# A change to a kernel

A Trainium2 kernel in raw Bass. Each change is traced through the code before it is run; then its result is given, and at the end why.

## The inputs

From the reference program:

~~~python
D_MODEL = 1024
BATCH = 1
SEQ = 256
DEPTH = 2
DEC_BATCH = 8
DEC_SEQ = 1
PAST_LEN = 2048
PAGE_SIZE = 128
N_A = DEPTH // 2
N_B = DEPTH - N_A
PLE_DIM = 256
CONV_W = 31
N_HEADS = 16
QK_NOPE = 64
QK_ROPE = 32
V_HEAD = 64
Q_LORA = 384
KV_LORA = 256
ROPE_THETA = 10000.0
SCALE = 1.0 / math.sqrt(QK_NOPE + QK_ROPE)
N_GROUPS = 4
EXPERTS_PER_GROUP = 8
N_EXPERTS = N_GROUPS * EXPERTS_PER_GROUP
TOP_K = 2
EXPERT_FF = 512
MOE_BLOCK = 128
Q_BLOCK = 128
EPS = 1e-6
kernel_name = 'yoco_conformer_mla_hmoe_step'
~~~

The reference program's inputs, by name, type and shape:

~~~text
x_prompt: float32 [1, 256, 1024]
x_sample: float32 [8, 1, 1024]
cache_conv: float32 [1, 8, 30, 1024]
cache_latent: float32 [160, 128, 256]
cache_kpe: float32 [160, 128, 32]
page_table: int32 [8, 16]
p_prompt: float32 [2, 1, 256, 256]
p_sample: float32 [2, 8, 1, 256]
g_mix: float32 [2, 1024]
g_ffn: float32 [2, 1024]
g_ple: float32 [2, 1024]
g_final: float32 [1024]
conv_w_in: float32 [1, 1024, 2048]
conv_b_in: float32 [1, 2048]
conv_w_dw: float32 [1, 31, 1024]
conv_b_dw: float32 [1, 1024]
conv_ln_g: float32 [1, 1024]
conv_ln_b: float32 [1, 1024]
conv_w_out: float32 [1, 1024, 1024]
conv_b_out: float32 [1, 1024]
g_kv_in: float32 [1024]
w_dkv: float32 [1024, 256]
g_kv_lat: float32 [256]
w_kr: float32 [1024, 32]
w_uk: float32 [256, 16, 64]
w_uv: float32 [256, 16, 64]
w_dq: float32 [1, 1024, 384]
g_q_lat: float32 [1, 384]
w_uq: float32 [1, 384, 1536]
w_o: float32 [1, 1024, 1024]
w_group: float32 [2, 1024, 4]
b_group: float32 [2, 4]
w_inner: float32 [2, 1024, 4, 8]
b_inner: float32 [2, 4, 8]
w_exp_gate: float32 [2, 32, 1024, 512]
w_exp_up: float32 [2, 32, 1024, 512]
w_exp_down: float32 [2, 32, 512, 1024]
w_ple_gate: float32 [2, 1024, 1024]
b_ple_gate: float32 [2, 1024]
w_ple_proj: float32 [2, 256, 1024]
~~~

## The kernel

This version passes the check below. Parts that the changes do not touch are left out, as marked.

~~~python
from contextlib import ExitStack
import concourse.bass as bass
from concourse import mybir
import math
import numpy as np
F32 = mybir.dt.float32
BF16 = mybir.dt.bfloat16
I32 = mybir.dt.int32
U32 = mybir.dt.uint32
ALU = mybir.AluOpType
ACT = mybir.ActivationFunctionType
AX = mybir.AxisListType
P = 128
D = 1024
DC = D // P
SEQ = 256
NB = 8
T = SEQ + NB
# ... lines 19 to 23 left out
CTX = CW - 1
H = 16
NOPE, ROPE, VH = 64, 32, 64
QL, KL = 384, 256
QC, KC = QL // P, KL // P
# ... lines 29 to 36 left out
SLOT = 32
# ... lines 38 to 41 left out
WIDE = OCT * SLOT
# ... lines 43 to 75 left out
VEC = {"g_mix": 0, "g_ffn": 16, "g_ple": 32, "g_final": 48, "b_in": 56, "b_dw": 72, "ln_g": 80, "ln_b": 88,
       "b_out": 96, "g_kv_in": 104, "b_ple": 112, "g_lat": 128, "g_q": 128 + KC}
NVEC = 128 + KC + QC
def constants():
# ... lines 80 to 89 left out
    half = ROPE // 2
# ... lines 91 to 113 left out
        self.sem = ctx.enter_context(nc.semaphore(name))
        self.base = 0
    def at(self, n):
        return self.base + n
    def ended(self, n):
        self.base += n
def setup_state(nc, ctx):
    s = Names()
    def sb(name, shape, dt=F32):
# ... lines 123 to 126 left out
    s.ones = sb("ones", [P, P])
# ... lines 128 to 134 left out
    s.rstd = sb("rstd", [P, T])
# ... lines 136 to 139 left out
    s.ps = ctx.enter_context(nc.psum_tensor("ps", [P, 8, 512], F32))
# ... lines 141 to 148 left out
    s.sums = Count(ctx, nc, "sums")
# ... lines 150 to 162 left out
    s.g_half = Count(ctx, nc, "g_half")
# ... lines 164 to 179 left out
    s.proj_mm = Count(ctx, nc, "proj_mm")
    s.proj_out = Count(ctx, nc, "proj_out")
    s.proj_act = Count(ctx, nc, "proj_act")
# ... lines 183 to 194 left out
    s.summed = Count(ctx, nc, "summed")
# ... lines 196 to 201 left out
    s.gained = Count(ctx, nc, "gained")
    s.squared = Count(ctx, nc, "squared")
    s.scaled = Count(ctx, nc, "scaled")
# ... lines 205 to 211 left out
    s.normed = Count(ctx, nc, "normed")
    s.prepared = Count(ctx, nc, "prepared")
# ... lines 214 to 234 left out
    for layer in range(2):
# ... lines 236 to 242 left out
        ov.g_half, ov.g_ready = sem("ov_g_half", layer), sem("ov_g_ready", layer)
# ... lines 244 to 254 left out
def chained(engine, count):
    made = [0]
    def link(instruction):
        made[0] += 1
        instruction.then_inc(count.sem, 1)
        engine.wait_ge(count.sem, count.at(made[0]))
    link.made = made
    return link
def turn(pe, s, g, pieces, banks=4):
    if g >= banks:
        sem = (s.turned_out_dve, s.turned_out_act)[g % 2]
        pe.wait_ge(sem.sem, (g - banks) // 2 + 1)
    for src, at in pieces:
# ... lines 268 to 272 left out
def turned_copy(nc, engine, s, g, copies, banks=4, on_act=None):
    on_act = g % 2 == 1 if on_act is None else on_act
    engine.wait_ge(s.turned.sem, g + 1)
    bank = s.ps[:, 8 - banks + g % banks, :]
# ... lines 277 to 282 left out
def cols_of(m, n, at=0):
# ... lines 284 to 292 left out
def rms_norm(nc, s, src, dst, gain, sq, rstd=None, chunks=DC, bank=3):
    n = Names()
    rstd = s.rstd if rstd is None else rstd
    squares_act, squares_dve, sums_at = s.squares_act.at(0), s.squares_dve.at(0), s.sums.at(1)
    rooted, inverted, normed = s.rooted.at(1), s.inverted.at(1), s.normed.at(1)
# ... lines 298 to 310 left out
    def sums(pe):
# ... lines 312 to 329 left out
    n.squares_on_act, n.squares_on_dve, n.sums, n.root_on_act, n.apply = \
        squares_on_act, squares_on_dve, sums, root_on_act, apply
    n.inverted = inverted
    n.ready = lambda c: normed + c
    return n
def conv_stage(nc, s, io, ctxT):
    with ExitStack() as ctx:
# ... lines 337 to 358 left out
        raw = acc
        squares = z[:, :, CTX:CTX + T]
# ... lines 361 to 376 left out
        for half in range(2):
# ... lines 378 to 393 left out
        with nc.Block() as block:
# ... lines 395 to 587 left out
            def _(pool):
                G_ = nc.gpsimd
                for half in (s.turned_out_dve, s.turned_out_act):
                    pool.wait_ge(half.sem, (g1 + len(side) + (half is s.turned_out_dve)) // 2)
                ctx4 = ctxT[:].rearrange("p c (b k) -> p c b k", k=CTX)
                G_.tensor_tensor(ctx4, ctx4, s.taps[:, :, 0:CTX].rearrange("p c (a k) -> p c a k", a=1)
                                 .broadcast_to([P, DC, NB, CTX]), ALU.mult).then_inc(s.ctx_tapped.sem, 1)
                pool.wait_ge(s.small_in.sem, s.small_in.at(128))
                for i in range(2):
                    a = VEC["g_ffn"] + DC * i
                    G_.tensor_tensor(s.router[:, i], s.router[:, i], s.vec[:, a:a + DC]
                                     .rearrange("p (k a) -> p k a", a=1).broadcast_to([P, DC, G + E]), ALU.mult)\
                        .then_inc(s.router_ready.sem, 1)
            @block.vector
            def _(dve):
# ... lines 603 to 647 left out
                for c in range(1, DC):
                    half = (s.squares_act, s.squares_dve)[c % 2]
# ... lines 650 to 717 left out
        for half in range(2):
# ... lines 719 to 775 left out
        project_residual(nc, s, 0, z[:, :, 0:T], w_out, s.uT, DC, bias=VEC["b_out"], before=mean_and_squares,
                         ready=lambda pe, k: pe.wait_ge(s.silued.sem, s.silued.at(k + 1)),
                         on_act=silu, on_dve=centre_and_norm, on_sync=stores)
# ... lines 779 to 787 left out
def project_residual(nc, s, layer, squares, w, xT, kc, bias=None, before=None, ready=None, on_act=None, on_dve=None,
                     on_sync=None):
# ... lines 790 to 793 left out
        def _(act):
            if on_act is not None:
                on_act(act)
            nc.scalar.activation(squares[:, DC - 1, 0:1], s.eps[:], ACT.Sqrt)
            for c in range(DC - 1):
                act.wait_ge(s.proj_out.sem, s.proj_out.at(c + 1))
                nc.scalar.activation(squares[:, c, :], s.hT[:, c, :], ACT.Square).then_inc(s.squared.sem, 1)
        @block.tensor
        def _(pe):
            if before is not None:
                before(pe)
            for m in range(DC):
                if m >= 2:
                    pe.wait_ge(s.proj_out.sem, s.proj_out.at(m - 1))
                for k in range(kc):
                    if ready is not None and m == 0:
                        ready(pe, k)
                    last = pe.matmul(s.ps[:, m % 2, 0:T], w[:, k, m * P:(m + 1) * P], xT[:, k, :],
                                     start=(k == 0), stop=(k == kc - 1))
                last.then_inc(s.proj_mm.sem, 1)
                if m:
                    pe.wait_ge(s.proj_out.sem, s.proj_out.at(m))
                    routed(pe, s, layer, m - 1)
        @block.vector
        def _(dve):
            if on_dve is not None:
                on_dve(dve)
            for m in range(DC):
                dve.wait_ge(s.proj_mm.sem, s.proj_mm.at(m + 1))
                if bias is None:
                    add = nc.vector.tensor_tensor(s.hT[:, m, :], s.ps[:, m % 2, 0:T], s.hT[:, m, :], ALU.add)
                else:
                    add = nc.vector.scalar_tensor_tensor(out=s.hT[:, m, :], in0=s.ps[:, m % 2, 0:T],
                                                         scalar=s.vec[:, bias + m:bias + m + 1], in1=s.hT[:, m, :],
                                                         op0=ALU.add, op1=ALU.add)
                add.then_inc(s.proj_out.sem, 1)
                if m >= 2:
                    dve.wait_ge(s.squared.sem, s.squared.at(m))
                    if m > 2:
                        dve.wait_ge(s.summed.sem, s.summed.at(m - 2))
                    nc.vector.tensor_tensor(s.rstd[:], s.rstd[:] if m > 2 else squares[:, 0, :], squares[:, m - 1, :],
                                            ALU.add).then_inc(s.summed.sem, 1)
# ... lines 836 to 864 left out
def expert_up(pe, s, up, xT, bank, ready=None):
# ... lines 866 to 879 left out
def route_stage(nc, s, io, layer, m):
    with ExitStack() as ctx:
        def sb(name, shape, dt=F32):
# ... lines 883 to 933 left out
        with nc.Block() as block:
            @block.sync
            def _(sp):
                first_up(sp, s, io, layer, 2)
                sp.wait_ge(s.up_done.sem, s.up_done.at(1))
                first_up(sp, s, io, layer, UPS)
            @block.tensor
            def _(pe):
# ... lines 942 to 966 left out
                on_dve, on_act = (g0 + len(groups) + 1) // 2, (g0 + len(groups)) // 2
# ... lines 968 to 979 left out
            def _(act):
# ... lines 981 to 994 left out
                def gained(out, src, gain):
# ... lines 996 to 999 left out
            def _(dve):
# ... lines 1001 to 1007 left out
                V.tensor_copy(counting[:, 1, :], col(s, "before"))
# ... lines 1009 to 1087 left out
                rest = select(nc, s, m.sel[:, :, P + SLOT:WIDE], early_rel, 0, P + SLOT)
# ... lines 1089 to 1153 left out
def select(nc, s, sel, rel, at, first=0):
# ... lines 1155 to 1173 left out
def dispatched(pe, s, m, f, bank, at=0):
    for c in (2 * f, 2 * f + 1):
        for t, (_, rows) in enumerate(TILES):
# ... lines 1177 to 1180 left out
    for t, (_, rows) in enumerate(TILES):
# ... lines 1182 to 1186 left out
def dispatch_copy(copy, s, layer, xT, f, bank, at=0):
# ... lines 1188 to 1195 left out
def experts_stage(nc, s, io, layer, m, block):
    with ExitStack() as ctx:
# ... lines 1198 to 1229 left out
        def on_pool(n):
# ... lines 1231 to 1238 left out
        def blocks_of(engine, n, block, quad_begins=None, quad_ends=None, after=None):
# ... lines 1240 to 1261 left out
        def _(pool):
            for p in range(DOWNS, CUT - 1):
                down_on(pool, p)
# ... lines 1265 to 1307 left out
        def _(pe):
# ... lines 1309 to 1392 left out
            for e, p in enumerate(ORDER):
# ... lines 1394 to 1403 left out
                else:
                    if e == FIRST[p]:
                        pe.wait_ge(s.up_in[p % UPS].sem, up_at(p))
                    ready = (lambda k: pe.wait_ge(s.xs_out.sem, s.xs_out.at(k // 2 + 1))) if e == 1 else None
# ... lines 1408 to 1436 left out
        def _(act):
            def gained(out, src, gain):
# ... lines 1439 to 1469 left out
            def projected(c):
                act.wait_ge(s.ple_mm.sem, s.ple_mm.at(c + 1))
                nc.scalar.copy(m.proj[:, c, :], s.ps[:, 5, 0:T]).then_inc(s.ple_out.sem, 1)
# ... lines 1473 to 1498 left out
            for n, c in enumerate(strip_order):
                act.wait_ge(s.added.sem, s.added.at(DC * quads + n + 1))
                gain = VEC["g_ple"] + DC * layer + c
                nc.scalar.activation(s.uT[:, c, :], s.hT[:, c, :], ACT.Copy, scale=s.vec[:, gain:gain + 1])\
                    .then_inc(s.gained.sem, 1)
        @block.vector
        def _(dve):
# ... lines 1506 to 1510 left out
            def choose(i):
                dve.wait_ge(s.xs_mm.sem, s.xs_mm.at(i * pairs))
                halves = select(nc, s, m.sel[:, :, :], m.rel, i * TOPK * 3)
                next(halves).then_inc(s.sel_half.sem, 1)
                dve.wait_ge(s.sel_half.sem, s.sel_half.at(i))
                next(halves).then_inc(s.sel_ready.sem, 1)
# ... lines 1517 to 1526 left out
            def gained(out, src, gain):
                return V.tensor_scalar(out, src, gain, None, ALU.mult)
            def weigh_more(b):
                halves = weigh(nc, m, P, more_share, col(s, "over_of")[:, b:b + 1])
                next(halves).then_inc(ov.g_half, 1)
                dve.wait_ge(ov.g_half, b + 1)
                next(halves).then_inc(ov.g_ready, 1)
            def more(q):
                g, j = group_of(TURNS + q)
                if j == 0:
# ... lines 1537 to 1542 left out
                    next(halves).then_inc(ov.sel_half, 1)
                    dve.wait_ge(ov.sel_half, b + 1)
                    next(halves).then_inc(ov.sel_ready, 1)
                    for f in range(pairs):
                        dve.wait_ge(ov.xs_mm, b * pairs + f + 1)
                        dispatch_copy(gained, s, layer, xsT[1], f, 5).then_inc(ov.xs_out, 1)
# ... lines 1549 to 1563 left out
            def weighed(out, slots, n):
                halves = weigh(nc, m, P, out, slots)
                next(halves).then_inc(s.g_half.sem, 1)
                dve.wait_ge(s.g_half.sem, s.g_half.at(n + 1))
                next(halves).then_inc(s.g_ready.sem, 1)
# ... lines 1569 to 1655 left out
        m.gained = [(c, s.gained.at(n + 1)) for n, c in enumerate(strip_order)]
        m.ups_done = s.up_done.at(0)
        s.gained.ended(DC)
        s.placed.ended(1)
        s.dve.ended(s.n_link)
# ... lines 1661 to 1667 stand in the diff
        m = Names()
        m.gates, m.row = sb("gates", [P, TOPK, 3]), sb("row", [P, TOPK, 3])
        m.over = sb("over", [1, 1 + MAX_OVER], I32)
        m.turns, m.turns_f = sb("turns", [P, 1], I32), sb("turns_f", [P, 1])
# ... lines 1672 to 1678 left out
        at = 0
        def part(*shape, rows=P):
# ... lines 1681 to 1684 left out
            names = "abc"[:len(shape)]
            if len(shape) == 1:
                return flat
            return flat.rearrange(f"p ({' '.join(names)}) -> p {' '.join(names)}", **dict(zip(names[1:], shape[1:])))
# ... lines 1689 to 1692 left out
        m.slot, m.beyond, m.shift = part(2, 3), part(2, 3), part(2, 3)
        m.cmp, m.later, m.owner = part(E, 8), part(MAX_OVER, E, rows=1), part(MAX_OVER, rows=1)
        route_stage(nc, s, io, layer, m)
        m.proj = m.u_rows[:, :, :].rearrange("p i d -> p (i d)")[:, 0:DC * T].rearrange("p (c t) -> p c t", c=DC)
# ... lines 1697 to 1702 stand in the diff
def load_ple_gate(sp, s, io, layer):
    w, src = ple_weights(s)[0], io["w_ple_gate"][layer].rearrange("(k p) n -> p k n", p=P)
    for q in range(4):
        cols = slice(2 * P * q, 2 * P * (q + 1))
# ... lines 1707 to 1709 left out
def ple_views(s):
    v = Names()
    room = s.w_ple[:, :, :].rearrange("p k n -> p (k n)")
    v.squares, v.latent_in, v.query_in = [room[:, n * DC * T:(n + 1) * DC * T].rearrange("p (c t) -> p c t", c=DC)
                                          for n in range(3)]
    return v
def ple_stage(nc, s, io, layer, m, block, on_sync=None):
    last = layer == 1
    sums = 2 if last else 3
    banks = (0, 1, 5, 7, 0, 1, 0, 1) if last else (0, 1, 5, 7) * 2
    before = [c - 1 - banks[c - 1::-1].index(banks[c]) if banks[c] in banks[:c] else None for c in range(DC)]
    v = ple_views(s)
    w, _ = ple_weights(s)
# ... lines 1723 to 1731 left out
        def _(sp):
            sp.wait_ge(s.up_done.sem, m.ups_done)
            on_sync(sp)
    @block.tensor
    def _(pe):
        def gate_products(c):
            if c % 2 == 0:
                pe.wait_ge(s.ple_in[c // 2].sem, s.ple_in[c // 2].at(16))
            if before[c] is not None:
                pe.wait_ge(s.scaled.sem, s.scaled.at(before[c] + 1))
            for n, (k, gained) in enumerate(m.gained):
                if c == 0:
                    pe.wait_ge(s.gained.sem, gained)
                mm = pe.matmul(s.ps[:, banks[c], 0:T], w[:, k, c * P:(c + 1) * P], s.uT[:, k, :],
                               start=(n == 0), stop=(n == DC - 1))
            mm.then_inc(s.proj_mm.sem, 1)
        def sum_of(rows, start, stop):
            return pe.matmul(s.ps[:, sums, 0:T], s.ones[:], rows, start=start, stop=stop)
        def turn_rows(c):
# ... lines 1751 to 1755 left out
            pe.transpose(s.ps[0:NB, 3, (c % 4) * P:(c % 4 + 1) * P], v.latent_in[:, c, SEQ:T],
                         col(s, "ident")).then_inc(s.rows_turned.sem, 1)
        def followed(c):
            if last:
                pe.wait_ge(s.gained.sem, s.gained.at(c + 1))
                turn_rows(c)
        for c in range(DC):
            gate_products(c)
            if c == 1:
                pe.wait_ge(s.summed.sem, s.summed.at(DC - 1))
                sum_of(s.rstd[:], True, True).then_inc(s.sums.sem, 1)
# ... lines 1767 to 1778 stand in the diff
            turned.then_inc(s.pe.sem, 1)
    @block.scalar
    def _(act):
        for c in range(DC):
            nc.scalar.activation(v.squares[:, c, :], s.hT[:, c, :], ACT.Square).then_inc(s.squares_act.sem, 1)
        act.wait_ge(s.sums.sem, s.sums.at(1))
        root(nc, s, s.rstd, sums, D).then_inc(s.rooted.sem, 1)
        for c in range(DC):
            act.wait_ge(s.scaled.sem, s.scaled.at(c + 1))
# ... lines 1788 to 1790 left out
            act.wait_ge(s.proj_out.sem, s.proj_out.at(c + 1))
            for at, dst in gains:
                gained = nc.scalar.activation(dst[:, c, :], s.hT[:, c, :], ACT.Copy,
                                              scale=s.vec[:, at + c:at + c + 1])
            gained.then_inc(s.gained.sem, 1)
            if last and c == 4:
                act.wait_ge(s.rows_turned.sem, s.rows_turned.at(4))
                nc.scalar.copy(y[0:NB, 2, 0:512], s.ps[0:NB, 3, :]).then_inc(s.rows_out.sem, 1)
        if last:
            act.wait_ge(s.sums.sem, s.sums.at(2))
            root(nc, s, s.rstd, sums, D).then_inc(s.rooted.sem, 1)
# ... lines 1802 to 1807 left out
            act.dma_start(io["out_y_prompt"][0, P:SEQ], y[:, 1, :]).then_inc(s.stores.sem, 16)
    @block.vector
    def _(dve):
        V = nc.vector
        link = chained(dve, s.dve)
        def square(c):
            dve.wait_ge(s.proj_out.sem, s.proj_out.at(c + 1))
            return V.tensor_tensor(v.squares[:, c, :], s.hT[:, c, :], s.hT[:, c, :], ALU.mult)
        for c in range(1, DC):
            dve.wait_ge(s.squares_act.sem, s.squares_act.at(c + 1))
            if c > 1:
                dve.wait_ge(s.summed.sem, s.summed.at(c - 1))
            V.tensor_tensor(s.rstd[:], s.rstd[:] if c > 1 else v.squares[:, 0, :], v.squares[:, c, :], ALU.add)\
                .then_inc(s.summed.sem, 1)
        dve.wait_ge(s.rooted.sem, s.rooted.at(1))
        V.reciprocal(s.rstd[:], s.rstd[:]).then_inc(s.inverted.sem, 1)
        dve.wait_ge(s.inverted.sem, s.inverted.at(1))
        for c in range(DC):
            dve.wait_ge(s.proj_mm.sem, s.proj_mm.at(c + 1))
            V.tensor_tensor(gate[:, c % 2, :], s.ps[:, banks[c], 0:T], s.rstd[:], ALU.mult)\
                .then_inc(s.scaled.sem, 1)
            if c:
                link(square(c - 1))
            if c > 1:
                if c > 2:
                    dve.wait_ge(s.summed.sem, s.summed.at(DC + c - 4))
                V.tensor_tensor(v.squares[:, 0, :], v.squares[:, 0, :], v.squares[:, c - 1, :], ALU.add)\
                    .then_inc(s.summed.sem, 1)
            dve.wait_ge(s.acted.sem, s.acted.at(c + 1))
            link(V.tensor_tensor(gate[:, c % 2, :], gate[:, c % 2, :], m.proj[:, c, :], ALU.mult))
            V.tensor_tensor(s.hT[:, c, :], s.hT[:, c, :], gate[:, c % 2, :], ALU.add)\
                .then_inc(s.proj_out.sem, 1)
        square(DC - 1).then_inc(s.squared.sem, 1)
        s.n_link = link.made[0]
        if last:
# ... lines 1843 to 1849 left out
            out.then_inc(s.normed.sem, 1)
            V.tensor_scalar(y[0:NB, 2, 512:D], s.ps[0:NB, 3, :], per_row[0:NB, 2:3], None, ALU.mult)
            dve.wait_ge(s.rows_out.sem, s.rows_out.at(1))
            V.tensor_scalar(y[0:NB, 2, 0:512], y[0:NB, 2, 0:512], per_row[0:NB, 2:3], None, ALU.mult)\
                .then_inc(s.normed.sem, 1)
    if last:
        @block.sync
        def _(sp):
            sp.wait_ge(s.normed.sem, s.normed.at(1))
            sp.dma_start(io["out_y_prompt"][0, 0:P], y[:, 0, :]).then_inc(s.stores.sem, 16)
            sp.wait_ge(s.normed.sem, s.normed.at(2))
# ... lines 1861 to 1866 stand in the diff
    s.proj_out.ended(DC)
    s.scaled.ended(DC)
    s.acted.ended(DC)
    s.gained.ended(DC)
    s.squared.ended(1)
    s.summed.ended(2 * DC - 3)
    s.squares_act.ended(DC)
    s.sums.ended(2)
    s.rooted.ended(2 if last else 1)
    s.inverted.ended(2 if last else 1)
    s.dve.ended(s.n_link)
NWQ = QC * H * P
def attention_weights(s):
    w = Names()
    at = [0]
    def part(slot, k, n):
        a = at[0]
        at[0] = a + k * n
        return up_room(s, slot)[:, a:a + k * n].rearrange("p (k n) -> p k n", k=k)
    w.kr = part(0, DC, 2 * ROPE)
    w.dkv = part(0, DC, KL)
    w.dq = part(0, DC, QL)
    w.uk = part(0, KC, H * NOPE)
    at[0] = 0
    w.uq = part(1, QC, H * P)
    w.uv = part(1, KC, H * VH)
    at[0] = 0
    w.o = part(PLE_SLOT, DC, D)
    return w
def load_attention(sp, s, io, w):
    inc = s.attn_in
    def load(dst, src, n):
        sp.dma_start(dst, src).then_inc(inc[n].sem, 16)
    load(w.dkv, io["w_dkv"].rearrange("(k p) n -> p k n", p=P), 0)
    load(w.kr[:, :, 0:ROPE], io["w_kr"].rearrange("(k p) n -> p k n", p=P), 0)
    load(w.dq, io["w_dq"][0].rearrange("(k p) n -> p k n", p=P), 1)
    uq = w.uq.rearrange("p k (h n) -> p k h n", n=P)
    src = io["w_uq"][0].rearrange("(k p) (h n) -> p k h n", p=P, n=NOPE + ROPE)
    for k in range(QC):
        load(uq[:, k, :, 0:NOPE + ROPE], src[:, k], 2)
    load(w.uk, io["w_uk"].rearrange("(k p) h n -> p k (h n)", p=P), 3)
    load(w.uv, io["w_uv"].rearrange("(k p) h n -> p k (h n)", p=P), 3)
def dense(pe, s, bank, w, a, m, xT, kc, cols=slice(0, T), ready=None):
    n = cols.stop - cols.start
    for k in range(kc):
        if ready is not None:
# ... lines 1913 to 1965 stand in the diff
            return stack.enter_context(nc.sbuf_tensor(name, shape, dt))
        cT = sb("cT", [P, KC, T])
        kpe = sb("kpeT", [ROPE, T])
        oT = sb("oT", [P, DC, T])
        c_new = sb("c_new", [NB, KL])
        qlat = sb("qlat", [P, KC, NB, 32])
        idx = sb("cache_rows", [P, NB], dt=I32)
        top, total = sb("s_max", [P, NB]), sb("s_sum", [P, NB])
        prompt = ExitStack()
        at = [0]
        def part(rows, *shape):
            a, n = at[0], int(np.prod(shape))
# ... lines 1978 to 1982 left out
        QT = part(NOPE + ROPE, H, T)
# ... lines 1984 to 1991 left out
        def roped(dst, bank, at, width=T, per_token=None):
            def result(V_, bank, link):
                cos = s.const[at:at + ROPE, rope:rope + T]
                sin = s.const[at + ROPE:at + 2 * ROPE, rope:rope + T]
                link(V_.tensor_tensor(tmp[at:at + ROPE, 0, :], bank[at:at + ROPE, 0:T], cos, ALU.mult))
                link(V_.tensor_tensor(tmp[at:at + ROPE, 1, :], bank[at + ROPE:at + 2 * ROPE, 0:T], sin, ALU.mult))
                add = V_.tensor_tensor(dst, tmp[at:at + ROPE, 0, :], tmp[at:at + ROPE, 1, :], ALU.add)
                if per_token is None:
                    return add
                link(add)
                return V_.tensor_tensor(dst, dst, per_token, ALU.mult)
            return result
        early = ExitStack()
        tmp = sb("rope_parts", [P, 2, T], early)
        raw = sb("latent_raw", [P, KC, T], early)
# ... lines 2007 to 2010 left out
        pagesf = sb("pages_f", [P, NB], early)
        def table(sp):
            with nc.allow_non_contiguous_dma(reason="a small table"):
# ... lines 2014 to 2019 stand in the diff
        scope = ExitStack()
        sq2 = sb("latent_squares", [P, KC, T], scope)
        rooted, inverted = s.rooted.at(1), s.inverted.at(1)
        s.rooted.ended(1)
        s.inverted.ended(1)
        latent_norm = rms_norm(nc, s, raw, cT, VEC["g_lat"], sq2, rstd2, KC, 4)
        def pool_part(pool):
            G_ = nc.gpsimd
            link = chained(pool, s.pool)
            pool.wait_ge(s.attn_in[0].sem, s.attn_in[0].at(32))
# ... lines 2030 to 2035 stand in the diff
            G_.memset(qlat[:], 0.0)
            G_.memset(qpe[:], 0.0)
            G_.memset(q_pairs[:], 0.0)
            pool.wait_ge(s.attn_in[2].sem, s.attn_in[2].at(48))
# ... lines 2040 to 2064 stand in the diff
        def invert(dve):
# ... lines 2066 to 2093 stand in the diff
                    last = pe.matmul(s.ps[:, b, :], cT[:, k, i * P:(i + 1) * P],
                                     w.uv[:, k, 512 * half:512 * half + 512], start=(k == 0), stop=(k == KC - 1))
                return last
            return ("job", products,
# ... lines 2098 to 2103 stand in the diff
                           kpe[:, 0:SEQ].rearrange("p (a t) -> p a t", a=1).broadcast_to([ROPE, H, SEQ]))
        chunked(nc, s, [("dve", lambda dve: query_norm.squares_on_dve()),
# ... lines 2106 to 2114 stand in the diff
        kpe_rows = s.rstd[:, 0:3 * ROPE].rearrange("p (i c) -> p i c", i=3)
        ccT = sb("cacheT", [P, KC, PAST], prompt)
        qpe_of = s.uT[:, :, :].rearrange("p c t -> p (c t)")[:, PAST // PER:PAST // PER + NB * P]\
            .rearrange("p (b j h) -> p b j h", j=PER, h=32)
# ... lines 2119 to 2121 left out
        for j in range(H // 2):
            groups.append(([(w.uk[:, k, j * P:(j + 1) * P], k * P) for k in range(KC)],
                           [(ukT[:, j, :], cols_of(P, KL))]))
        for i, (t0, n) in enumerate(TILES):
# ... lines 2126 to 2132 left out
        with nc.Block() as block:
            @block.sync
            def _(sp):
                on_dve, on_act = turned(g0 + len(groups))
                sp.wait_ge(s.turned_out_dve.sem, on_dve)
                sp.wait_ge(s.turned_out_act.sem, on_act)
                out = [(io["out_latent_prompt"][0].rearrange("(i p) c -> p i c", p=P), rows[:, 0:2, :]),
                       (io["out_kpe_prompt"][0].rearrange("(i p) c -> p i c", p=P), kpe_rows[:, 0:2, :]),
                       (io["out_latent_sample"].rearrange("b s c -> (b s) c"), rows[0:NB, 2, :]),
                       (io["out_kpe_sample"].rearrange("b s c -> (b s) c"), kpe_rows[0:NB, 2, :])]
                for dst, src in out:
                    sp.dma_start(dst, src).then_inc(s.stores.sem, 16)
            @block.gpsimd
            def _(pool):
                load_cache(pool, s, io, caches, idx, 0)
            @block.tensor
            def _(pe):
                for k, (pieces, _) in enumerate(groups):
                    turn(pe, s, g0 + k, pieces)
                on_dve, on_act = turned(g0 + H // 2)
                pe.wait_ge(s.turned_out_dve.sem, on_dve)
                pe.wait_ge(s.turned_out_act.sem, on_act)
                pe.wait_ge(s.gated.sem, s.gated.at(1))
                for k in range(KC):
                    for j in range(H // 2):
                        a = (k * H + 2 * j) * NB
                        last = pe.matmul(s.ps[:, 0, a:a + 2 * NB], ukT[:, j, k * P:(k + 1) * P], q_pairs[:, j, :],
                                         start=True, stop=True)
                last.then_inc(s.pe.sem, 1)
            @block.scalar
            def _(act):
                for k, (_, copies) in enumerate(groups):
                    if (g0 + k) % 2 == 1:
                        turned_copy(nc, act, s, g0 + k, copies)
            @block.vector
            def _(dve):
                nc.vector.memset(qpe_of[:], 0.0).then_inc(s.prepared.sem, 1)
# ... lines 2170 to 2176 left out
                on_dve, on_act = turned(g0 + len(groups))
                dve.wait_ge(s.turned_out_dve.sem, on_dve)
                dve.wait_ge(s.turned_out_act.sem, on_act)
                nc.vector.tensor_copy(c_new[:], rows[0:NB, 2, :])
                nc.vector.tensor_copy(qpe[:, :, 0:H].rearrange("p b h -> p h b"), QT[NOPE:NOPE + ROPE, :, SEQ:T])
                dve.wait_ge(s.prepared.sem, s.prepared.at(1))
# ... lines 2183 to 2210 left out
def attention(nc, s, io, QT, KT, V, ccT, qlat, qpe, caches, idx, top, total, ob, oT, probs, sc, qpe_of, sample):
    with ExitStack() as ctx:
# ... lines 2213 to 2234 left out
        with nc.Block() as block:
            @block.gpsimd
            def _(pool):
                for b in range(1, NB):
                    if b >= 2:
                        pool.wait_ge(s.att_o.sem, s.att_o.at(b - 1))
                    load_cache(pool, s, io, caches, idx, b)
            @block.sync
            def _(sp):
                sp.wait_ge(s.stores.sem, s.stores.at(64))
# ... lines 2245 to 2322 left out
            def _(dve):
                link = chained(dve, s.dve)
                V_ = nc.vector
# ... lines 2326 to 2429 left out
def outputs_stage(nc, s, io, w, cT, kpe, c_new, qlat, qpe, caches, ob, top, total, oT, sample):
    with ExitStack() as ctx:
# ... lines 2432 to 2434 left out
        squares = sb("residual_squares", [P, DC, T])
# ... lines 2436 to 2447 left out
        with nc.Block() as block:
            @block.sync
            def _(sp):
                first_down(sp, s, io, 1, 0)
                first_down(sp, s, io, 1, 1)
                sp.wait_ge(s.pe.sem, s.pe.at(1))
                load_ple_proj(sp, s, io, 1)
                sp.wait_ge(s.pe.sem, s.pe.at(3))
                first_up(sp, s, io, 1, 0)
                sp.wait_ge(s.pe.sem, s.pe.at(4))
                first_up(sp, s, io, 1, 1)
            @block.gpsimd
            def _(pool):
                nc.gpsimd.memset(oS[:], 0.0).then_inc(s.prepared.sem, 1)
            @block.tensor
            def _(pe):
# ... lines 2464 to 2470 left out
                def route(c):
                    pe.wait_ge(s.proj_out.sem, s.proj_out.at(c + 1))
# ... lines 2473 to 2478 left out
                def maxima_turned():
# ... lines 2480 to 2484 left out
                    pe.matmul(new, kpe[:, SEQ:T], qpe[:, :, 0:H], start=False, stop=True).then_inc(s.pe.sem, 1)
# ... lines 2486 to 2492 left out
                def factors_turned():
                    pe.wait_ge(s.gated.sem, s.gated.at(1))
                    pe.transpose(s.ps[:, 5, 0:NB], alpha[:].rearrange("b g h -> b (g h)"),
                                 col(s, "ident", slice(0, NB))[:, 0:NB]).then_inc(s.pe.sem, 1)
# ... lines 2497 to 2507 left out
                def values():
                    pe.wait_ge(s.gated.sem, s.gated.at(3))
                    for h in range(H):
                        r = VH * (h % 2)
                        for k in range(KC):
                            rhs = olat[:, k, :].rearrange("p (b h) -> p b h", h=H)[:, :, h]
                            last = pe.matmul(s.ps[r:r + VH, 1, (h // 2) * NB:(h // 2 + 1) * NB],
                                             w.uv[:, k, h * VH:(h + 1) * VH], rhs, start=(k == 0), stop=(k == KC - 1))
                    last.then_inc(s.pe.sem, 1)
# ... lines 2517 to 2529 left out
                pe.wait_ge(s.attn_in[4].sem, s.attn_in[4].at(16))
# ... lines 2531 to 2552 left out
            def _(act):
                act.wait_ge(s.att_max.sem, s.att_max.at(end + 1))
                nc.scalar.activation(spr[:], s.ps[:, 0, :], ACT.Exp, bias=bias[:, end:end + 1], scale=SCALE,
                                     accum_out=total[:, end:end + 1]).then_inc(s.att_exp.sem, 1)
                act.wait_ge(s.h_ready.sem, s.h_ready.at(1))
                nc.scalar.activation(alpha[:], alpha[:], ACT.Exp, scale=SCALE)
                nc.scalar.activation(p_new[:], p_new[:], ACT.Exp, scale=SCALE).then_inc(s.acted.sem, 1)
                act.wait_ge(s.pe.sem, s.pe.at(5))
                nc.scalar.copy(out_rows[:], s.ps[:, 3, 0:q4]).then_inc(s.acted.sem, 1)
                nc.scalar.activation(squares[:, DC - 1, 0:1], s.eps[:], ACT.Sqrt)
                act.wait_ge(s.gated.sem, s.gated.at(5))
                for c in range(DC - 1):
                    act.wait_ge(s.proj_out.sem, s.proj_out.at(c + 1))
                    nc.scalar.activation(squares[:, c, :], s.hT[:, c, :], ACT.Square).then_inc(s.squared.sem, 1)
            @block.vector
            def _(dve):
                V_ = nc.vector
                link = chained(dve, s.dve)
                def add(m):
                    dve.wait_ge(s.proj_mm.sem, s.proj_mm.at(m + 1))
                    V_.tensor_tensor(s.hT[:, m, 0:SEQ], s.ps[:, 6 + m % 2, 0:SEQ], s.hT[:, m, 0:SEQ], ALU.add)\
                        .then_inc(s.proj_out.sem, 1)
                def sum_squares(m):
                    dve.wait_ge(s.squared.sem, s.squared.at(m + 1))
                    if m > 1:
                        dve.wait_ge(s.summed.sem, s.summed.at(m - 1))
                    V_.tensor_tensor(s.rstd[:], s.rstd[:] if m > 1 else squares[:, 0, :], squares[:, m, :], ALU.add)\
                        .then_inc(s.summed.sem, 1)
# ... lines 2581 to 2620 left out
                V_.tensor_copy(olat[:].rearrange("p k n -> p (k n)"), s.ps[:, 0, 0:KC * P]).then_inc(s.gated.sem, 1)
                add(3)
                dve.wait_ge(s.prepared.sem, s.prepared.at(1))
# ... lines 2624 to 2647 left out
        s.dve.ended(s.n_link)
        s.proj_mm.ended(DC)
        s.proj_out.ended(DC)
        s.squared.ended(DC - 1)
        s.summed.ended(DC - 2)
def build(nc, io):
    with ExitStack() as ctx:
        s = setup_state(nc, ctx)
        s.cache_in = [Count(ctx, nc, f"cache_in{i}") for i in range(2)]
        s.attn_in = [Count(ctx, nc, f"attn_in{i}") for i in range(5)]
        with ExitStack() as layer:
# ... lines 2659 to 2666 stand in the diff
        'conv_ln_b', 'conv_w_out', 'conv_b_out', 'g_kv_in', 'w_dkv', 'g_kv_lat', 'w_kr', 'w_uk', 'w_uv', 'w_dq',
        'g_q_lat', 'w_uq', 'w_o', 'w_group', 'b_group', 'w_inner', 'b_inner', 'w_exp_gate', 'w_exp_up',
        'w_exp_down', 'w_ple_gate', 'b_ple_gate', 'w_ple_proj']
_VECTORS = ['g_mix', 'g_ffn', 'g_ple', 'g_final', 'conv_b_in', 'conv_b_dw', 'conv_ln_g', 'conv_ln_b', 'conv_b_out',
            'g_kv_in', 'b_ple_gate', 'g_kv_lat', 'g_q_lat']
_OUTS = [("y_prompt", (1, SEQ, D)), ("y_sample", (NB, 1, D)), ("conv_prompt", (1, 1, CTX, D)),
         ("conv_sample", (1, NB, CTX, D)), ("latent_prompt", (1, SEQ, KL)), ("kpe_prompt", (1, SEQ, ROPE)),
         ("latent_sample", (NB, 1, KL)), ("kpe_sample", (NB, 1, ROPE))]
# ... lines 2675 to 2679 left out
def kernel(**inputs):
# ... lines 2681 to 2685 left out
    for name, a in laid_out(inputs).items():
        arrays[f"in_{name}_dram"] = a
        args[name] = nc.dram_tensor(f"in_{name}_dram", a.shape, _mybir.dt.from_np(a.dtype),
                                    kind="ExternalInput").ap()
    for name, shape in _OUTS:
# ... lines 2691 to 2694 left out
~~~

## The check

Each version is built for the chip and then run in the instruction-level simulator with its race detector on. The run must end, and the outputs must be finite and agree with the reference within bounds. A version can fail by a data race, a semaphore race, a deadlock, NaN or inf, wrong values, a read of memory that it has not written, or a refusal by the build. The simulator fills memory that was never written with NaN and refuses most reads of bytes that still belong to an earlier tile.

## Change 1, to the kernel above

~~~diff
--- before.py
+++ after.py
@@ -1661,7 +1661,7 @@
         s.diag_ready.ended(2)
         s.wide_mm.ended(2)
         s.wide_out.ended(2 * TOPK)
-def moe(nc, s, io, layer, on_sync=None):
+def moe(nc, s, io, layer, on_sync=None, then=None):
     with ExitStack() as ctx:
         def sb(name, shape, dt=F32):
             return ctx.enter_context(nc.sbuf_tensor(f"{name}{layer}", shape, dt))
@@ -1697,6 +1697,9 @@
         with nc.Block() as block:
             experts_stage(nc, s, io, layer, m, block)
             ple_stage(nc, s, io, layer, m, block, on_sync)
+            if then is not None:
+                ctx.close()
+                then(block, m)
 def ple_weights(s):
     gate = up_view(s, PLE_SLOT).rearrange("p a k f -> p (a k f)").rearrange("p (k n) -> p k n", k=DC)
     return gate, s.area[:, AREA - PLE // P * D:AREA].rearrange("p (k n) -> p k n", n=D)
@@ -1767,12 +1770,12 @@
             if c >= 2:
                 followed(c - 2)
         followed(DC - 2)
-        pe.wait_ge(s.summed.sem, s.summed.at(2 * DC - 3))
-        sum_of(v.squares[:, 0, :], True, False)
-        pe.wait_ge(s.squared.sem, s.squared.at(1))
-        sum_of(v.squares[:, DC - 1, :], False, True).then_inc(s.sums.sem, 1)
-        followed(DC - 1)
         if last:
+            pe.wait_ge(s.summed.sem, s.summed.at(2 * DC - 3))
+            sum_of(v.squares[:, 0, :], True, False)
+            pe.wait_ge(s.squared.sem, s.squared.at(1))
+            sum_of(v.squares[:, DC - 1, :], False, True).then_inc(s.sums.sem, 1)
+            followed(DC - 1)
             pe.wait_ge(s.rooted.sem, s.rooted.at(2))
             for i, (t0, n) in enumerate(TILES):
                 turned = pe.transpose(s.ps[0:n, 0, i * P:(i + 1) * P], s.rstd[:, t0:t0 + n], col(s, "ident"))
@@ -1861,6 +1864,10 @@
             sp.dma_start(io["out_y_sample"].rearrange("b s d -> (b s) d"), y[0:NB, 2, :])\
                 .then_inc(s.stores.sem, 16)
             sp.wait_ge(s.stores.sem, s.stores.at(48))
+    m.chunk_ready = [s.gained.at(c + 1) for c in range(DC)]
+    m.low_banks_read = s.scaled.at(6)
+    m.all_summed, m.last_squared, m.last_sum = s.summed.at(2 * DC - 3), s.squared.at(1), s.sums.at(2)
+    m.gate_done, m.h_done = s.proj_mm.at(DC), s.proj_out.at(DC)
     for landed in s.ple_in:
         landed.ended(16)
     s.proj_mm.ended(DC)
@@ -1913,53 +1920,52 @@
             ready(k)
         last = pe.matmul(s.ps[0:m, bank, 0:n], w[:, k, a:a + m], xT[:, k, cols], start=(k == 0), stop=(k == kc - 1))
     return last
-def chunked(nc, s, steps, on_act=None, on_pool=None, on_sync=None, act_results={}):
+def chunked(nc, s, steps, block, on_act=None, on_pool=None, on_sync=None, act_results={}, goes_on=False):
     with_act = sorted(act_results)
     n_jobs = sum(kind == "job" for kind, *_ in steps)
-    with nc.Block() as block:
-        if on_sync is not None:
-            block.sync(on_sync)
-        if on_pool is not None:
-            block.gpsimd(on_pool)
-        @block.scalar
-        def _(act):
-            if on_act is not None:
-                on_act(act)
-            for n in with_act:
-                act.wait_ge(s.proj_mm.sem, s.proj_mm.at(n + 1))
-                act_results[n](s.ps[:, n % 3, :]).then_inc(s.proj_act.sem, 1)
-        @block.tensor
-        def _(pe):
-            n = 0
-            for kind, work, *_ in steps:
-                if kind == "pe":
-                    work(pe)
-                elif kind == "job":
-                    if n >= 3:
-                        pe.wait_ge(s.proj_out.sem, s.proj_out.at(n - 2))
-                        if n - 3 in act_results:
-                            pe.wait_ge(s.proj_act.sem, s.proj_act.at(with_act.index(n - 3) + 1))
-                    work(pe, n % 3).then_inc(s.proj_mm.sem, 1)
-                    n += 1
-        @block.vector
-        def _(dve):
-            link = chained(dve, s.dve)
-            n = 0
-            for kind, work, *result in steps:
-                if kind == "dve":
-                    work(dve)
-                elif kind == "job":
-                    dve.wait_ge(s.proj_mm.sem, s.proj_mm.at(n + 1))
-                    if n:
-                        dve.wait_ge(s.proj_out.sem, s.proj_out.at(n))
-                    result[0](nc.vector, s.ps[:, n % 3, :], link).then_inc(s.proj_out.sem, 1)
-                    n += 1
-            s.n_link = link.made[0]
+    if on_sync is not None:
+        block.sync(on_sync)
+    if on_pool is not None:
+        block.gpsimd(on_pool)
+    @block.scalar
+    def _(act):
+        if on_act is not None:
+            on_act(act)
+        for n in with_act:
+            act.wait_ge(s.proj_mm.sem, s.proj_mm.at(n + 1))
+            act_results[n](s.ps[:, n % 3, :]).then_inc(s.proj_act.sem, 1)
+    @block.tensor
+    def _(pe):
+        n = 0
+        for kind, work, *_ in steps:
+            if kind == "pe":
+                work(pe)
+            elif kind == "job":
+                if n >= 3 or goes_on:
+                    pe.wait_ge(s.proj_out.sem, s.proj_out.at(n - 2))
+                    if n - 3 in act_results:
+                        pe.wait_ge(s.proj_act.sem, s.proj_act.at(with_act.index(n - 3) + 1))
+                work(pe, n % 3).then_inc(s.proj_mm.sem, 1)
+                n += 1
+    @block.vector
+    def _(dve):
+        link = chained(dve, s.dve)
+        n = 0
+        for kind, work, *result in steps:
+            if kind == "dve":
+                work(dve)
+            elif kind == "job":
+                dve.wait_ge(s.proj_mm.sem, s.proj_mm.at(n + 1))
+                if n:
+                    dve.wait_ge(s.proj_out.sem, s.proj_out.at(n))
+                result[0](nc.vector, s.ps[:, n % 3, :], link).then_inc(s.proj_out.sem, 1)
+                n += 1
+        s.n_link = link.made[0]
     s.proj_mm.ended(n_jobs)
     s.proj_out.ended(n_jobs)
     s.proj_act.ended(len(with_act))
     s.dve.ended(s.n_link)
-def mla_stage(nc, s, io):
+def mla_stage(nc, s, io, block, m):
     w = attention_weights(s)
     with ExitStack() as ctx:
         def sb(name, shape, stack=ctx, dt=F32):
@@ -2014,6 +2020,7 @@
                 for r in range(8):
                     sp.dma_start(pages[r:P:8, :], io["page_table"].rearrange("b j -> j b"))\
                         .then_inc(s.pages_in.sem, 16)
+            sp.wait_ge(s.proj_mm.sem, m.gate_done)
             sp.dma_start(w.o, io["w_o"][0].rearrange("(k p) n -> p k n", p=P)).then_inc(s.attn_in[4].sem, 16)
         half = ROPE // 2
         v = ple_views(s)
@@ -2030,6 +2037,7 @@
             G_.tensor_copy(w.kr[:, :, ROPE:ROPE + half], w.kr[:, :, half:ROPE])
             G_.tensor_copy(w.kr[:, :, ROPE + half:2 * ROPE], w.kr[:, :, 0:half]).then_inc(s.prepared.sem, 1)
             pool.wait_ge(s.pages_in.sem, s.pages_in.at(128))
+            pool.wait_ge(s.proj_out.sem, m.h_done)
             link(G_.tensor_copy(pagesf[:], pages[:]))
             link(G_.tensor_scalar(pagesf[:], pagesf[:], 8.0, col(s, "sub"), ALU.mult, ALU.add))
             G_.tensor_copy(idx[:], pagesf[:])
@@ -2040,25 +2048,44 @@
             uq = w.uq.rearrange("p k (h n) -> p (k h) n", n=P)
             a = NOPE + ROPE
             G_.tensor_copy(uq[:, :, a:a + half], uq[:, :, NOPE + half:a])
-            G_.tensor_copy(uq[:, :, a + half:a + ROPE], uq[:, :, NOPE:NOPE + half])
+            G_.tensor_copy(uq[:, :, a + half:a + ROPE], uq[:, :, NOPE:NOPE + half]).then_inc(s.prepared.sem, 1)
         def act_part(act):
+            act.wait_ge(s.sums.sem, m.last_sum)
             root(nc, s, s.rstd, 3, D).then_inc(s.rooted.sem, 1)
             act.wait_ge(s.proj_out.sem, s.proj_out.at(KC))
             latent_norm.squares_on_act()
             latent_norm.root_on_act(act)
         def raw_result(dst, c):
             return lambda V_, bank, link: V_.tensor_tensor(dst[:, c, :], bank[:, 0:T], s.rstd[:], ALU.mult)
+        firsts = [(w.dkv, 0), (w.dkv, P), (w.kr, 0)]
+        def all_but_last(pe):
+            pe.wait_ge(s.scaled.sem, m.low_banks_read)
+            pe.wait_ge(s.attn_in[0].sem, s.attn_in[0].at(32))
+            for b, (weights, a) in enumerate(firsts):
+                if weights is w.kr:
+                    pe.wait_ge(s.prepared.sem, s.prepared.at(1))
+                for k in range(DC - 1):
+                    if b == 0:
+                        pe.wait_ge(s.gained.sem, m.chunk_ready[k])
+                    pe.matmul(s.ps[0:min(P, weights.shape[2]), b, 0:T], weights[:, k, a:a + min(P, weights.shape[2])],
+                              v.latent_in[:, k, :], start=(k == 0), stop=False)
+            pe.wait_ge(s.summed.sem, m.all_summed)
+            pe.matmul(s.ps[:, 3, 0:T], s.ones[:], v.squares[:, 0, :], start=True, stop=False)
+            pe.wait_ge(s.squared.sem, m.last_squared)
+            pe.matmul(s.ps[:, 3, 0:T], s.ones[:], v.squares[:, DC - 1, :], start=False, stop=True)\
+                .then_inc(s.sums.sem, 1)
+            pe.wait_ge(s.gained.sem, m.chunk_ready[DC - 1])
+        def last_product(pe, b):
+            weights, a = firsts[b]
+            n = min(P, weights.shape[2])
+            return pe.matmul(s.ps[0:n, b, 0:T], weights[:, DC - 1, a:a + n], v.latent_in[:, DC - 1, :],
+                             start=False, stop=True)
         def latent(c):
-            def products(pe, b):
-                return dense(pe, s, b, w.dkv, c * P, P, v.latent_in, DC)
-            return "job", products, raw_result(raw, c)
+            return "job", last_product, raw_result(raw, c)
         def down_query(c):
             def products(pe, b):
                 return dense(pe, s, b, w.dq, c * P, P, v.query_in, DC)
             return "job", products, raw_result(raw_q, c)
-        def rotary_key(pe, b):
-            pe.wait_ge(s.prepared.sem, s.prepared.at(1))
-            return dense(pe, s, b, w.kr, 0, 2 * ROPE, v.latent_in, DC)
         def raw_squares(dve):
             dve.wait_ge(s.proj_out.sem, s.proj_out.at(KC))
             latent_norm.squares_on_dve()
@@ -2066,28 +2093,29 @@
             dve.wait_ge(s.rooted.sem, rooted)
             nc.vector.reciprocal(s.rstd[:], s.rstd[:]).then_inc(s.inverted.sem, 1)
             dve.wait_ge(s.inverted.sem, inverted)
-        chunked(nc, s, [("dve", invert),
-                        ("pe", lambda pe: pe.wait_ge(s.attn_in[0].sem, s.attn_in[0].at(32))),
-                        latent(0), latent(1), ("dve", raw_squares),
-                        ("job", rotary_key, roped(kpe[:], None, 0, per_token=s.rstd[0:ROPE, :])),
+        chunked(nc, s, [("dve", invert), ("pe", all_but_last), latent(0), latent(1), ("dve", raw_squares),
+                        ("job", last_product, roped(kpe[:], None, 0, per_token=s.rstd[0:ROPE, :])),
                         ("pe", lambda pe: pe.wait_ge(s.attn_in[1].sem, s.attn_in[1].at(16))),
                         down_query(0), ("pe", latent_norm.sums), down_query(1), ("dve", latent_norm.apply),
-                        down_query(2)],
+                        down_query(2)], block,
                 on_act=act_part, on_pool=pool_part, on_sync=table)
         s.pool.ended(2)
-        s.prepared.ended(1)
+        s.prepared.ended(2)
         scope.close()
         def query(h):
             rot = roped(QT[NOPE:NOPE + ROPE, h, :], None, NOPE)
             def products(pe, b):
                 ready = (lambda k: pe.wait_ge(s.normed.sem, query_norm.ready(k))) if h == 0 else None
+                if h == 0:
+                    pe.wait_ge(s.prepared.sem, s.prepared.at(0))
                 return dense(pe, s, b, w.uq, h * P, P, cq, QC, ready=ready)
             return "job", products, rot
         def keys(j):
             def result(V_, bank, link):
                 V_.tensor_copy(KT[0:NOPE, 2 * j, :], bank[0:NOPE, 0:SEQ])
                 return V_.tensor_copy(KT[0:NOPE, 2 * j + 1, :], bank[NOPE:P, 0:SEQ])
-            return ("job", lambda pe, b: dense(pe, s, b, w.uk, j * P, P, cT, KC, slice(0, SEQ)), result)
+            ready = (lambda pe: lambda k: pe.wait_ge(s.normed.sem, latent_norm.ready(k))) if j == 0 else lambda pe: None
+            return ("job", lambda pe, b: dense(pe, s, b, w.uk, j * P, P, cT, KC, slice(0, SEQ), ready(pe)), result)
         def values(i, half):
             def products(pe, b):
                 for k in range(KC):
@@ -2098,6 +2126,7 @@
                     lambda V_, bank, link: V_.tensor_copy(V[i][:, 512 * half:512 * half + 512], bank))
         query_norm = rms_norm(nc, s, raw_q, cq, VEC["g_q"], sb("query_squares", [P, QC, T], early), chunks=QC)
         def queries_act(act):
+            act.wait_ge(s.proj_out.sem, s.proj_out.at(0))
             query_norm.squares_on_act()
             query_norm.root_on_act(act)
             nc.scalar.copy(KT[NOPE:NOPE + ROPE, :, :],
@@ -2106,9 +2135,10 @@
                         ("pe", lambda pe: pe.wait_ge(s.attn_in[3].sem, s.attn_in[3].at(32))),
                         keys(0), keys(1), ("pe", query_norm.sums), keys(2), keys(3), ("dve", query_norm.apply)]
                 + [keys(j) for j in range(4, H // 2)] + [query(h) for h in range(H)]
-                + [values(i, half) for i in range(2) for half in range(2)], on_act=queries_act,
-                act_results={H // 2 + h: lambda bank, h=h: nc.scalar.copy(QT[0:NOPE, h, :], bank[0:NOPE, 0:T])
+                + [values(i, half) for i in range(2) for half in range(2)], block, on_act=queries_act,
+                goes_on=True, act_results={H // 2 + h: lambda bank, h=h: nc.scalar.copy(QT[0:NOPE, h, :], bank[0:NOPE, 0:T])
                              for h in range(H)})
+        yield
         early.close()
         sample = sb("s_probs", [P, 512]), sb("s_probsT", [P, PER, P]), sb("s_bias", [P, NB])
         rows = sb("latent_rows", [P, 3, KL], prompt)
@@ -2659,8 +2689,14 @@
             s.taps = layer.enter_context(nc.sbuf_tensor("taps", [P, DC, CW], F32))
             ctxT = layer.enter_context(nc.sbuf_tensor("ctxT", [P, DC, NB * CTX], F32))
             conv_stage(nc, s, io, ctxT)
-        moe(nc, s, io, 0, lambda sp: load_attention(sp, s, io, attention_weights(s)))
-        mla_stage(nc, s, io)
+        rest = []
+        def latents(block, m):
+            mla = mla_stage(nc, s, io, block, m)
+            next(mla)
+            rest.append(mla)
+        moe(nc, s, io, 0, lambda sp: load_attention(sp, s, io, attention_weights(s)), latents)
+        for _ in rest[0]:
+            pass
         moe(nc, s, io, 1)
 _INS = ['x_prompt', 'x_sample', 'cache_conv', 'cache_latent', 'cache_kpe', 'page_table', 'p_prompt', 'p_sample',
         'g_mix', 'g_ffn', 'g_ple', 'g_final', 'conv_w_in', 'conv_b_in', 'conv_w_dw', 'conv_b_dw', 'conv_ln_g',
~~~

### Trace

**1. Hunks in order.**
- `moe` takes `then`. Inside its Block it closes `ctx` and calls `then(block, m)`.
- - `ple_stage`: its second sum is emitted only if `last`. Thresholds are stored on `m` before the `ended` calls.
- `chunked` uses a given block and gains `goes_on`.
- `mla_stage` takes `block, m`. `table` waits for `gate_done` before `w.o`, and the Pool waits for `h_done`.
- `prepared` is incremented twice.
- ACT waits for `last_sum`. `all_but_last` fills banks 0, 1, 2 and sums into bank 3; `last_product` finishes each bank.
- `query`, `keys` and `queries_act` gain waits. `yield` splits the generator.
- `build` drives the generator.

**2. Thresholds.** Are the `m.` values absolute and taken at the right base? They precede `s.proj_mm.ended(DC)` and the other `ended` calls, so `s.scaled.at(6)` is the sixth scaling of this layer. `all_summed` is 13. The DVE gives 7 in its first loop (c = 1..7) and 6 in its second (c = 2..7), so 13 agrees. `last_sum` is `sums.at(2)`. The first increment comes at c == 1, the second from `all_but_last`. `s.sums.ended(2)` therefore stays true for layer 0.

**3. Banks 0 to 2.** Layer 0 has `banks = (0, 1, 5, 7) * 2`. Bank 0 holds c = 0 and 4, bank 1 holds c = 1 and 5. The sixth `scaled` increment is c = 5, so both banks have been read when `pe.wait_ge(s.scaled.sem, m.low_banks_read)` passes. Bank 2 is not used by the printed gate. Its expert readers precede the `added`/`gained` chain, so far as the printed lines show. The DVE may still read banks 5 and 7, which are other banks.

**4. Open groups.** Three groups stay open at once, in banks 0, 1 and 2, and the sum goes to bank 3. The Trainium skill on PSUM says that a first matmul clears written-bits over its own bank and quadrants only, so no group clears another. The closing jobs are latent(0) at n=0, latent(1) at n=1 and rotary at n=2, with `b = n % 3` = 0, 1, 2, matching `firsts`. Widths are 128, 128 and 64. Chunks 0..6 come early and chunk 7 comes last.

**5. Inputs of those products.** Chunk k is awaited by `m.chunk_ready[k]` in the b=0 pass and holds for b=1 and 2 on the same queue. Chunk 7 is awaited before `last_product`. The increment sits on the last of the ACT instructions for a chunk, and ScalarE's queue is FIFO. The weights wait for `attn_in[0]` at 32 (two DMAs), and `w.kr` also for `prepared.at(1)`.

**6. Bank 3 and `s.rstd`.** Could the second sum overwrite the first before ACT reads it? The 13th `summed` follows the DVE wait on `rooted.at(1)`, so the first root has finished. Could ACT overwrite `s.rstd` while the DVE scales by it? `last_sum` needs `squared`, which follows all eight scalings in the DVE queue, and each scaling feeds the completed `acted`/link chain. The new `rooted` is `at(1)` after `ple_stage` ended its own, and `invert` waits for it.

**7. Deadlock.** Pool: `attn_in[0]`, `kr` copies (prepared 1), pages, then `h_done`. PE needs only prepared 1 before its first jobs, and `h_done` depends on gate products that are already ahead in the PE queue. Sync: attention loads, pages, `gate_done`, `w.o`. The loads precede the wait. ACT waits for `sums`, which PE posts after DVE work of the previous stage. No cycle appears.

**8. The join of the two `chunked` calls.** First call: six jobs, banks 0, 1, 2, 0, 1, 2; n=3 waits for `proj_out.at(1)`. Second call: n=0 waits for `at(-2)`, that is four results, and bank 0's last reader was the fourth. n=1 waits for five, n=2 for six. n=11 (after the first query at n=8) waits for `proj_act` 1. `n - 3` = -3 is in no `act_results`. Exact.

**9. Waits that went with the Block.** `keys(0)` waits for `normed` through `latent_norm.ready(k)`; later keys and values follow it on PE. `query(0)` waits for `prepared.at(0)` after `ended(2)`, that is both increments. ACT waits for `proj_out.at(0)`, six results, before squaring `raw_q` and copying `kpe`.

The DVE has no such wait before `query_norm.squares_on_dve()`. Does it read `raw_q[2]` just written? The Trainium skill on VectorE says same-engine reads after writes need a semaphore. Job 5 itself waits for `proj_out.at(5)`, so `raw_q[0]` and `raw_q[1]` have completed; only chunk 2 would be exposed. The body of `squares_on_dve` is left out. The printed `(s.squares_act, s.squares_dve)[c % 2]` elsewhere suggests even chunks on ACT, which would put chunk 2 behind ACT's wait. No fault can be shown.

**10. `query_squares` over `latent_squares`.** `scope.close()` frees the latter while no block boundary separates them. ACT writes after six results. The last of these comes after `latent_norm.apply` in the DVE queue, which depends on the sums PE made from the old squares. The old reads are finished.

**11. `ctx.close()` inside the Block.** New tensors may lie over `m.proj` and other `moe` buffers. DVE writes (`raw`, `raw_q`, `cT`) follow its own last reads through `invert`'s wait for `rooted`, which ACT posts only after `last_sum`. Pool writes to `pagesf`, `idx` and `qlat` follow `h_done`, the last addition, which also follows ACT's sigmoid through `acted`. ACT writes follow `last_sum`.

The exception is the DMA into `pages`. In `table` it precedes `sp.wait_ge(s.proj_mm.sem, m.gate_done)`, and the only wait printed ahead of it is `up_done`. If `pages` lies over a `moe` buffer still in use by the expert tail or the gate, that is a race. Its allocation and the sizes of the `moe` buffers are left out, so no overlap can be shown.

**12. `w.o` and the remaining counts.** `w.o` replaces the gate weights in `PLE_SLOT`; `gate_done` is the eighth gate product. `prepared.ended(2)` equals two increments. `s.pool.ended(2)` is unchanged and the two links remain. The rebinding of `block` later in `mla_stage` comes after both `chunked` calls. The generator keeps its stacks open over `yield`, and `moe`'s stack is already empty when its `with` ends.

**13. Weighing.** No printed line gives a certain fault. Bank reuse, counters and the join are exact to the count. The riskiest new access is memory reuse after `ctx.close()`: Pool is closed by `pool.wait_ge(s.proj_out.sem, m.h_done)` and ACT by `m.last_sum`, while the early `pages` DMA remains open as a possible data race. The forecast is a pass, with a data race as the main alternative.

Verdict before the run: it passes the check (chance of passing: 66 in 100).

### Result

The version passed the check.

## Why change 1 passed

A near version failed with a data race:

~~~text
RaceCondition: Single-core race (core 0)
WRITE(cache_rows) without proper synchronization with prior op READ(wide0) which is DVE instruction #589, but this WRITE is only synchronized with DVE instructions through #583.
[cut]
~~~

From that version to this one:

~~~diff
--- before.py
+++ after.py
@@ -2038,8 +2038,8 @@
             G_.tensor_copy(w.kr[:, :, ROPE + half:2 * ROPE], w.kr[:, :, 0:half]).then_inc(s.prepared.sem, 1)
             pool.wait_ge(s.pages_in.sem, s.pages_in.at(128))
+            pool.wait_ge(s.proj_out.sem, m.h_done)
             link(G_.tensor_copy(pagesf[:], pages[:]))
             link(G_.tensor_scalar(pagesf[:], pagesf[:], 8.0, col(s, "sub"), ALU.mult, ALU.add))
             G_.tensor_copy(idx[:], pagesf[:])
-            pool.wait_ge(s.proj_out.sem, m.h_done)
             G_.memset(qlat[:], 0.0)
             G_.memset(qpe[:], 0.0)
@@ -2049,5 +2049,5 @@
             a = NOPE + ROPE
             G_.tensor_copy(uq[:, :, a:a + half], uq[:, :, NOPE + half:a])
-            G_.tensor_copy(uq[:, :, a + half:a + ROPE], uq[:, :, NOPE:NOPE + half])
+            G_.tensor_copy(uq[:, :, a + half:a + ROPE], uq[:, :, NOPE:NOPE + half]).then_inc(s.prepared.sem, 1)
         def act_part(act):
             act.wait_ge(s.sums.sem, m.last_sum)
@@ -2101,5 +2101,5 @@
                 on_act=act_part, on_pool=pool_part, on_sync=table)
         s.pool.ended(2)
-        s.prepared.ended(1)
+        s.prepared.ended(2)
         scope.close()
         def query(h):
@@ -2107,4 +2107,6 @@
             def products(pe, b):
                 ready = (lambda k: pe.wait_ge(s.normed.sem, query_norm.ready(k))) if h == 0 else None
+                if h == 0:
+                    pe.wait_ge(s.prepared.sem, s.prepared.at(0))
                 return dense(pe, s, b, w.uq, h * P, P, cq, QC, ready=ready)
             return "job", products, rot
~~~

The easiest place to break is the memory reuse after `ctx.close()`. `then(block, m)` allocates the `mla_stage` tensors over the tensors freed from `moe` while `ple_stage` still runs in the same Block, so no block boundary separates old readers from new writers.

The message shows one such overlap: a WRITE to `cache_rows`, the name behind `idx`, meets DVE instruction #589 reading `wide0`. The only printed write to it is `G_.tensor_copy(idx[:], pagesf[:])`.

In the near version, `pool.wait_ge(s.proj_out.sem, m.h_done)` stood after that copy. Ahead of that copy, `pool_part` had waited only for `attn_in[0]`, `pages_in` and its own links; the message finds it ordered with DVE only through #583.

This version puts the wait before the first `pagesf` write. `m.h_done` is `s.proj_out.at(DC)`, the eighth addition into `s.hT`, which follows DVE's `moe` reads on its queue, #589 likely among them. The deciding rule comes from the message: a write over reused bytes must be synchronized with their last reader.

The near diff also adds `prepared.at(0)` before the first query, covering Pool's copies inside `uq`. The printed part of the message does not name that pair, so the run shown does not tell what the older form does there.

On a chip. No chip run of this version is shown, and a pass in the simulator leaves that open.

The trace in hindsight. The forecast was right. Steps 11 and 13 decided it: step 13 took the reuse after `ctx.close()` as the riskiest place, and step 11 closed Pool's writes with `h_done`, the wait whose position the near version had wrong.

Recounted: 7 + 6 = 13 `summed`, six jobs in the first `chunked`, `at(-2)` meaning four results, two `prepared` increments. All agree. 

Two points left open rested on left-out lines: which chunks `squares_on_dve` reads in step 9, and where `pages` lies in step 11. The pass settles both for the simulator only: the detector found no race on `raw_q` or on the early `pages` DMA. Step 11's "ACT's sigmoid" guesses at a function in left-out lines; of its ordering through `acted`, the DVE's wait is printed.

To carry over. When a stage is merged into the previous stage's Block and its tensors reuse freed memory, check for each engine that the wait for the old readers stands before that engine's first write to a new tensor, not merely before its larger writes.
